# A change to a kernel

A Trainium2 kernel in Tile. Each change is traced through the code before it is run; then its result is given, and at the end why.

## The inputs

From the reference program:

~~~python
D_MODEL = 1024
BATCH = 1
SEQ = 256
DEPTH = 2
GRID_W = 64
CTX_LEN = 256
HEAD_DIM = 64
A_Q_HEADS = 16
A_KV_HEADS = 4
A_GROUP = A_Q_HEADS // A_KV_HEADS
WINDOW = 128
BLOCK = 128
B_HEADS = D_MODEL // (2 * HEAD_DIM)
N_EXPERTS = 16
N_GROUPS = 4
GROUP_SIZE = N_EXPERTS // N_GROUPS
TOP_K = 2
GROUP_SCORE_K = 2
D_EXPERT = D_MODEL // 2
ROPE_THETA = 10000.0
N_A_LAYERS = (DEPTH + 1) // 2
N_B_LAYERS = DEPTH // 2
DEEPNORM_ALPHA = (2 * DEPTH) ** 0.25
DEEPNORM_BETA = (8 * DEPTH) ** -0.25
LN_EPS = 1e-6
SUBLN_EPS = 1e-5
NEG_INF = -1e30
ATTN_SCALE = HEAD_DIM ** -0.5
kernel_name = "hybrid_swa_diffattn_sharedrouter_moe_dit"
F32 = jnp.float32
_drawn_inputs = setup_inputs
def setup_inputs(seed: int = 0) -> dict:
    key = jax.random.key(seed)
    ks = jax.random.split(key, 22)
    def nrm(k, shape, scale):
        return jax.random.normal(k, shape, F32) * scale
    D = D_MODEL
    qa = A_Q_HEADS * HEAD_DIM
    kva = A_KV_HEADS * HEAD_DIM
    dq = B_HEADS * 2 * HEAD_DIM
    return {
        "x": nrm(ks[0], (BATCH, SEQ, D), 1.0),
        "c": nrm(ks[1], (BATCH, D), 1.0),
        "ctx": nrm(ks[2], (BATCH, CTX_LEN, D), 1.0),
        "c_ctx": nrm(ks[3], (D,), 1.0),
        "w_ada": nrm(ks[4], (DEPTH, D, 6 * D), 0.5 * D ** -0.5),
        "b_ada": nrm(ks[5], (DEPTH, 6 * D), 0.02),
        "wqkv_a": nrm(ks[6], (N_A_LAYERS, D, qa + 2 * kva), D ** -0.5),
        "wo_a": nrm(ks[7], (N_A_LAYERS, qa, D), qa ** -0.5 * DEEPNORM_BETA),
        "sink_a": nrm(ks[8], (N_A_LAYERS, A_Q_HEADS), 0.5),
        "wqkv_b": nrm(ks[9], (N_B_LAYERS, D, 3 * dq), D ** -0.5),
        "wo_b": nrm(ks[10], (N_B_LAYERS, dq, D), dq ** -0.5 * DEEPNORM_BETA),
        "lambda_b": nrm(ks[11], (N_B_LAYERS, 4, HEAD_DIM), 0.1),
        "subln_b": 1.0 + nrm(ks[12], (N_B_LAYERS, 2 * HEAD_DIM), 0.02),
        "ln_attn_g": 1.0 + nrm(ks[13], (DEPTH, D), 0.02),
        "ln_attn_b": nrm(ks[14], (DEPTH, D), 0.02),
        "ln_ffn_g": 1.0 + nrm(ks[15], (DEPTH, D), 0.02),
        "ln_ffn_b": nrm(ks[16], (DEPTH, D), 0.02),
        "w_router": nrm(ks[17], (D, N_EXPERTS), D ** -0.5),
        "router_bias": nrm(ks[18], (N_EXPERTS,), 0.01),
        "w_gate": nrm(ks[19], (DEPTH, N_EXPERTS, D, D_EXPERT), D ** -0.5),
        "w_up": nrm(ks[20], (DEPTH, N_EXPERTS, D, D_EXPERT), D ** -0.5),
        "w_down": nrm(ks[21], (DEPTH, N_EXPERTS, D_EXPERT, D), D_EXPERT ** -0.5 * DEEPNORM_BETA),
    }
def setup_inputs(seed=0):
    import zlib
    import numpy as np
    out = dict(_drawn_inputs(seed))
    spreads = {}
    factors = {'b_ada': 3.048,
     'sink_a': 43.319,
     'lambda_b': 5.329,
     'subln_b': 113.424,
     'router_bias': 2.817}
    for name, (base, spread) in spreads.items():
        noise = np.random.default_rng([zlib.crc32(name.encode()), seed]).standard_normal(out[name].shape)
        drawn = base * np.exp(spread * noise) if base else spread * noise
        out[name] = __import__('jax').numpy.asarray(drawn.astype(out[name].dtype))
    for name, factor in factors.items():
        out[name] = (out[name] * factor).astype(out[name].dtype)
    return out
~~~

## The kernel

This version passes the check below. Parts that the changes do not touch are left out, as marked.

~~~python
import math
from contextlib import ExitStack
import concourse.bass as bass
import concourse.tile as tile
from concourse import mybir
from concourse.bass import ds
from concourse._compat import with_exitstack
FT = mybir.dt.float32
I32 = mybir.dt.int32
AF = mybir.ActivationFunctionType
OP = mybir.AluOpType
AX = mybir.AxisListType
D = 1024
NT = 4
ALPHA = 4.0 ** 0.25
LAM_INIT = 0.8 - 0.6 * math.exp(-0.3)
NEG = -1e30
BIG = 65536.0
SCALE = 0.125
C_ID, C_TRI, C_ONE, C_M0, C_M1 = 0, 128, 256, 384, 512
C_SEL = 640
C_HALF = 642
C_V = 643
C_E512 = 651
C_L = 667
# ... lines 26 to 29 left out
C_COS = 956
C_SIN = 1084
C_LOW = 1212
C_QM2 = 1340
NCON = 1341
NPAR = 561
@with_exitstack
def backbone(ctx: ExitStack, tc: tile.TileContext, xin, cv, consts, params, w_ada, lnrows, wqkv_a, wo_a,
             wqkv_b, wo_b, w_gu, w_dn, out, dbg=None):
    nc = tc.nc
    RING, WMIX, WMOE = 5, 2, 2
    keep = ctx.enter_context(tc.tile_pool(name="keep", bufs=1))
    ring = ctx.enter_context(tc.tile_pool(name="ring", bufs=RING))
    psum = ctx.enter_context(tc.tile_pool(name="psum", bufs=2, space=bass.MemoryType.PSUM))
    small = ctx.enter_context(tc.tile_pool(name="small", bufs=4))
    BANKS = {"acc": 2, "sc": 4, "tp": 2}
    def bank(tag="acc"):
        return psum.tile([128, 512], FT, tag=tag, name=tag, bufs=BANKS[tag])
    def show(name, ap):
        if dbg is not None and name in dbg:
            nc.gpsimd.dma_start(dbg[name], ap)
    stream = []
    for s in (2, 0, 3, 1):
        stream.append(("ada", 0, s))
    stream.append(("qkva", 2))
    rest = [("ada", 0, s) for s in (4, 5, 6, 7, 8, 9, 10, 11)] + [("ada", 1, s) for s in (2, 3, 0, 1, 4, 5, 6, 7, 8, 9, 10, 11)]
    stream += rest[:4] + [("qkva", 0)] + rest[4:8] + [("qkva", 1)] + rest[8:]
    stream += [("woa", 0), ("woa", 1)]
    ORDER = [list(range(16)), list(range(15, -1, -1))]
    def experts(l):
        r = []
        for e in ORDER[l]:
            r += [("gu", l, e, 0), ("gu", l, e, 1), ("dn", l, e)]
        return r
    stream += experts(0)
    for s in (2, 3, 4, 5, 0, 1):
        stream.append(("qkvb", s))
    stream += [("wob", 0), ("wob", 1)]
    stream += experts(1)
    where = {"ada": w_ada, "qkva": wqkv_a, "woa": wo_a, "gu": w_gu, "dn": w_dn, "qkvb": wqkv_b, "wob": wo_b}
    ready = {}
    state = {"next": 0, "routed": False, "used": None}
    pools = [[ring, RING, len(stream), None]]
    lent = {}
    def pump(most=99):
        while state["next"] < len(stream) and most > 0:
            for p in pools:
                if p[1] and state["next"] < p[2]:
                    break
            else:
                return
            most -= 1
            p[1] -= 1
            key = stream[state["next"]]
            src = where[key[0]]
            for i in key[1:]:
                src = src[i]
            t = p[0].tile([128, 4096], FT, tag="w", name="w")
            if key[0] in ("gu", "dn") and key[1] == 1 and state["routed"]:
                if state["used"] != key[2]:
                    state["used"] = key[2]
                    state["n"] = nc.values_load(nch[1][0:1, key[2]:key[2] + 1], min_val=0, max_val=16,
                                                engines=[mybir.EngineType.SP])
                nc.sync.dma_start(t, src, cond=state["n"] > 0)
            else:
                nc.sync.dma_start(t, src)
            ready[key] = t
            lent[key] = p
            state["next"] += 1
    def weight(*key):
        return ready[key]
    def done(*key):
        del ready[key]
        lent.pop(key)[1] += 1
        pump()
    def widen(name, n, last):
        cm = tc.tile_pool(name=name, bufs=n, side="right")
        pools.append([cm.__enter__(), n, stream.index(last) + 1, cm])
        pump()
    def narrow():
        while len(pools) > 1:
            pools.pop()[3].__exit__(None, None, None)
    con = keep.tile([128, NCON], FT, name="con")
    tmp = tc.tile_pool(name="start", bufs=1)
    start = tmp.__enter__()
    cvr = start.tile([16, 128], FT, name="cvr")
# ... lines 116 to 118 left out
    X = keep.tile([128, NT, D], FT, name="X")
    nc.gpsimd.dma_start(X, xin.rearrange("(t p) d -> p t d", p=128))
    pump()
    par = keep.tile([128, NPAR], FT, name="par")
# ... lines 123 to 133 left out
    mhalf = keep.tile([128, 1], FT, name="mhalf")
# ... lines 135 to 138 left out
    modc = keep.tile([128, 2, 2, 48], FT, name="modc")
    cst = keep.tile([128, 8, 32], FT, name="cst")
    nc.vector.memset(cst, 0.0)
    sl = start.tile([16, 128], FT, name="sl")
# ... lines 143 to 148 left out
    lam = keep.tile([128, 8], FT, name="lam")
    lscr = start.tile([128, 64], FT, name="lscr")
# ... lines 151 to 157 left out
    subg = keep.tile([128, 1], FT, name="subg")
    nc.vector.tensor_scalar(subg, colt[:, 128:129], 1.0 - LAM_INIT, None, op0=OP.mult)
    tmp.__exit__(None, None, None)
    def ada(P, l, s):
        w = weight("ada", l, s).rearrange("p (k n) -> p k n", k=8)
        ps = bank()
        for k in range(8):
            c = k % 4
            nc.tensor.matmul(ps[32 * c:32 * c + 32, :], cst[:, k, :], w[:, k, :], start=k < 4, stop=k >= 4,
                             tile_position=(0, 32 * c))
        done("ada", l, s)
        tmp = P.tile([128, 512], FT, name="adat", bufs=1)
        nc.scalar.activation(tmp, ps, AF.Copy)
        p2 = bank()
        for j in range(4):
            nc.tensor.matmul(p2[:, 2 * j:2 * j + 2], tmp[:, 128 * j:128 * j + 128], con[:, C_SEL:C_SEL + 2],
                             start=True, stop=True)
        b = colt[:, 48 * l + 4 * s:48 * l + 4 * s + 4]
        for z in range(2):
            nc.vector.tensor_add(modc[:, l, z, 4 * s:4 * s + 4], p2[:, z:8:2], b)
    def mod_rows(l):
# ... lines 179 to 183 left out
        bt = small.tile([128, 2, 8], FT, name="bt", bufs=1)
# ... lines 185 to 189 left out
        mr = small.tile([96, 128], FT, name="mr", bufs=1)
        nc.vector.tensor_copy(mr, pt[:96, :128])
        nc.gpsimd.dma_start(modD[l], mr)
    def row_bcast(pool, l, v, z, name):
        t = pool.tile([128, D], FT, name=name, bufs=1)
        src = modD[l][48 * z + 8 * v:48 * z + 8 * v + 8, :].rearrange("a b -> (a b)")
        nc.gpsimd.dma_start(t, src[None, :].to_broadcast([128, D]))
        return t
    def mod_bcast(H, l, z):
        return [row_bcast(H, l, v, z, f"h{i}") for i, v in enumerate((2, 4, 3))]
    def first_rows(H, l):
        return mod_bcast(H, l, 0) + [ln_bcast(H, l, 0, "h3")]
    def features(H):
        t = [H.tile([128, D], FT, name=f"h{i}") for i in range(4)]
        return [t[c // 2][:, 512 * (c % 2):512 * (c % 2) + 512] for c in range(8)]
    def ln_bcast(pool, l, i, name):
        t = pool.tile([128, D], FT, name=name, bufs=1)
        nc.gpsimd.dma_start(t, lnrows[l, i:i + 1, :].to_broadcast([128, D]))
        return t
    def transposed(hT):
        for c in range(8):
            pt = bank("tp")
            for t in range(NT):
                nc.tensor.transpose(pt[:, 128 * t:128 * t + 128], X[:, t, 128 * c:128 * c + 128], ident)
            if c % 2:
                nc.vector.tensor_copy(hT[c], pt)
            else:
                nc.scalar.activation(hT[c], pt, AF.Copy)
    def modulate(hT, l, c0, c1):
        sc = small.tile([128, 2, 8], FT, name="sc1", bufs=2)
        nc.vector.tensor_scalar(sc[:, :, c0:c1], modc[:, l, :, 8 + c0:8 + c1], 1.0, None, op0=OP.add)
        for c in range(c0, c1):
            for z in range(2):
                h = hT[c][:, 256 * z:256 * z + 256]
                nc.vector.tensor_scalar(h, h, sc[:, z, c:c + 1], modc[:, l, z, c:c + 1], op0=OP.mult, op1=OP.add)
    def project(ps, hT, w, t):
        for k in range(8):
            nc.tensor.matmul(ps, hT[k][:, 128 * t:128 * t + 128], w[:, k, :], start=k == 0, stop=k == 7)
    def rope(pool, ps, dst, t, nh, dup=1):
        cos = con[:, C_COS + 64 * t:C_COS + 64 * t + 64]
        sin = con[:, C_SIN + 64 * t:C_SIN + 64 * t + 64].rearrange("p (r b d) -> p r b d", r=2, b=2)
        t1 = pool.tile([128, 512], FT, name="rt1", bufs=2)
        t2 = pool.tile([128, 512], FT, name="rt2", bufs=1)
# ... lines 233 to 246 left out
    def rstd_of(var, eps, n, pool=small):
        r = pool.tile([128, n], FT, name="rstd")
        nc.vector.tensor_scalar(r, var, eps, None, op0=OP.add)
        r2 = pool.tile([128, n], FT, name="rstd2")
        nc.gpsimd.tensor_tensor(r2, r, mhalf.to_broadcast([128, n]), op=OP.pow)
        return r2
    def normed(pool, tt):
        st = small.tile([128, 2, 6], FT, name="bst")
        for i in range(2):
            nc.vector.bn_stats(st[:, i, :], tt[:, 512 * i:512 * i + 512])
        mv = small.tile([128, 2], FT, name="bmv")
        nc.vector.bn_aggr(mv, st.rearrange("p a b -> p (a b)"))
        r = rstd_of(mv[:, 1:2], 1e-6, 1)
        nc.vector.tensor_scalar(tt, tt, mv[:, 0:1], r, op0=OP.subtract, op1=OP.mult)
    def attention_a(P, H, hT, qT):
        kz = P.tile([128, 4, 512], FT, name="kz", bufs=1)
        va = P.tile([128, NT, 256], FT, name="va", bufs=1)
# ... lines 264 to 266 left out
        def next_ada(n=1):
            for _ in range(n):
                if todo:
                    _, l, s = todo.pop(0)
                    ada(P, l, s)
                    if s == 11:
                        mod_rows(l)
        w = weight("qkva", 2).rearrange("p (k n) -> p k n", k=8)
        for t in range(NT):
# ... lines 276 to 280 left out
            kd = P.tile([128, 256], FT, name="kd", bufs=2)
# ... lines 282 to 292 left out
        def queries(s, t):
# ... lines 294 to 298 left out
            q = P.tile([128, 512], FT, name="q", bufs=2)
# ... lines 300 to 310 left out
        live = {}
        def scores(c, t, i):
            k0, nk = (0, 512) if t < 2 else (256, 256)
            kv = 2 * c + i
            if i == 0:
                live[c, t] = small.tile([128, 2, 4], FT, name="rp"), {}
            mx = small.tile([128, 4], FT, name="mx")
# ... lines 318 to 328 left out
            nm = small.tile([128, 4], FT, name="nm")
            sk = nsink[:, 4 * kv:4 * kv + 4]
            nc.vector.scalar_tensor_tensor(nm, mx, -SCALE, sk, op0=OP.mult, op1=OP.min)
            dm = small.tile([128, 3, 4], FT, name="dm")
            nc.vector.tensor_sub(dm[:, 0], nm, sk)
            prs = []
            for g in range(4):
                pr = P.tile([128, 512], FT, name="pr", bufs=8)
# ... lines 337 to 343 left out
        def values(c, t, i):
# ... lines 345 to 348 left out
            for kc in range(nkc):
# ... lines 350 to 352 left out
                pT = P.tile([128, 512], FT, name="pT", bufs=8)
# ... lines 354 to 361 left out
            rB = P.tile([128, 4, 2, 64], FT, name="rB", bufs=1)
# ... lines 363 to 366 left out
            rT = P.tile([128, 512], FT, name="q", bufs=2)
# ... lines 368 to 389 left out
    def attention_b(P, H, hT, oT):
        kT = P.tile([128, 8, 512], FT, name="kT", bufs=1)
        vb = P.tile([128, NT, D], FT, name="vb", bufs=1)
        qz = P.tile([128, 8, 2, 128], FT, name="qz", bufs=1)
        nc.gpsimd.memset(qz[64:128, :, 0, :], 0.0)
        nc.gpsimd.memset(qz[0:64, :, 1, :], 0.0)
        for s in range(2):
            w = weight("qkvb", 2 + s).rearrange("p (k n) -> p k n", k=8)
            for t in range(NT):
# ... lines 399 to 402 left out
                q = P.tile([128, 512], FT, name="q", bufs=2)
# ... lines 404 to 419 left out
        for t in range(2):
            for s in range(2):
# ... lines 422 to 426 left out
                q = P.tile([128, 512], FT, name="q", bufs=2)
# ... lines 428 to 437 left out
            def scores(h):
                mx = small.tile([128, 2], FT, name="mxb")
                den = small.tile([128, 2], FT, name="denb")
                nm = small.tile([128, 2], FT, name="nmb")
                prs = []
                for m in range(2):
# ... lines 444 to 447 left out
                    pr = P.tile([128, 512], FT, name="pr", bufs=4)
                    nc.scalar.activation(pr, ps, AF.Exp, bias=nm[:, m:m + 1], scale=SCALE, accum_out=den[:, m:m + 1])
                    prs.append(pr)
                cf = small.tile([128, 2], FT, name="cfb")
                if h % 4 == 0:
                    live["po"] = bank()
                    live["dd"] = small.tile([128, 4], FT, name="dd")
# ... lines 455 to 459 left out
            def values(h):
# ... lines 461 to 465 left out
                aT = P.tile([128, 512], FT, name="pT", bufs=3)
# ... lines 467 to 472 left out
                od = P.tile([128, 4, 128], FT, name="od", bufs=2)
                nc.vector.tensor_tensor(od, po.rearrange("p (h d) -> p h d", h=4),
                                        dd[:, :, None].to_broadcast([128, 4, 128]), op=OP.mult)
                sq = P.tile([128, 128], FT, name="sq", bufs=1)
                ss = small.tile([128, 4], FT, name="ss")
                for j in range(4):
                    nc.scalar.activation(sq, od[:, j, :], AF.Square, accum_out=ss[:, j:j + 1])
                ms = small.tile([128, 4], FT, name="ms")
# ... lines 481 to 494 left out
    gates = [keep.tile([128, 2, NT], FT, name="gates")] * 2
    ixx = [keep.tile([128, 128], I32, name="ixx")] * 2
    ixy = [keep.tile([128, 128], I32, name="ixy")] * 2
    ixz = [keep.tile([128, 128], I32, name="ixz")] * 2
    nch = [keep.tile([128, 16], I32, name="nch")] * 2
    def mix_out(P, H, l, oT, name, nt, rows):
# ... lines 501 to 503 left out
        R = Router(P, l, nt)
        stats = {}
        def attended(t):
# ... lines 507 to 509 left out
            st = small.tile([128, 2, 6], FT, name="bst")
            for n in range(2):
# ... lines 512 to 518 left out
                tm = P.tile([128, 512], FT, name="tm", bufs=2)
# ... lines 520 to 526 left out
            mv = small.tile([128, 2], FT, name="bmv")
            nc.vector.bn_aggr(mv, st.rearrange("p a b -> p (a b)"))
            r = rstd_of(mv[:, 1:2], 1e-6, 1)
            nm = small.tile([128, 1], FT, name="nmr")
# ... lines 531 to 533 left out
        def normalise(t):
            r, nm, a2, b2 = stats.pop(t)
            x = X[:, t, :]
            nc.scalar.activation(x, x, AF.Identity, scale=r, bias=nm)
            h2 = P.tile([128, D], FT, name="h2", bufs=2)
            for eng, q in ((nc.vector, slice(0, 512)), (nc.gpsimd, slice(512, 1024))):
                eng.tensor_mul(h2[:, q], x[:, q], a2[:, q])
                eng.tensor_add(h2[:, q], h2[:, q], b2[:, q])
            nc.scalar.dma_start(x2D[l][256 * t:256 * t + 256, :].rearrange("(p s) d -> p (s d)", s=2), h2)
            nc.gpsimd.tensor_mul(x, x, g)
            nc.gpsimd.tensor_add(x, x, b)
# ... lines 545 to 554 left out
    class Router:
        def __init__(self, P, l, nt):
            self.P, self.l, self.nt = P, l, nt
            self.sel = P.tile([128, nt, 16], FT, name="r_sel", bufs=1)
            self.s = P.tile([128, nt, 16], FT, name="r_s", bufs=1)
            self.lists = bank("sc")
            self.w = P.tile([128, nt // 2, 8, 32], FT, name="r_w", bufs=1)
            self.c = P.tile([128, nt // 2, 32], FT, name="r_c", bufs=1)
# ... lines 563 to 572 left out
        def sm(self, shape, name, dt=FT, bufs=1):
            return self.P.tile([128] + shape, dt, name="r_" + name, bufs=bufs)
        def ranks(self, v, n, name):
            vj = v[:, :, None, :].to_broadcast([128, n, 4, 4])
            vi = v[:, :, :, None].to_broadcast([128, n, 4, 4])
            L = con[:, C_L:C_L + 16].rearrange("p (i j) -> p i j", i=4)
# ... lines 579 to 585 left out
            nc.vector.tensor_reduce(r, gt, op=OP.add, axis=AX.X)
            return r
        def turn(self, t, n):
            z = t // 2
            hr = self.P.tile([128, 4, 128], FT, name="hr", bufs=2)
            pt = bank("tp")
            for j in range(4):
                nc.tensor.transpose(pt[:, 128 * j:128 * j + 128], X[:, t, 512 * n + 128 * j:512 * n + 128 * j + 128], ident)
            nc.scalar.activation(hr, pt.rearrange("p (j k) -> p j k", j=4), AF.Copy)
            if n == 0:
                self.logits[t] = bank("sc")
            pl = self.logits[t]
            for j in range(4):
                nc.tensor.matmul(pl[:, :16], hr[:, j, :], self.w[:, z, 4 * n + j, 0:16], start=n == 0 and j == 0,
                                 stop=n == 1 and j == 3)
            if n == 0:
                return
            r, o = self.off.pop(t)
            nc.vector.scalar_tensor_tensor(self.s[:, t], pl[:, :16], r, o, op0=OP.mult, op1=OP.add)
            nc.scalar.activation(self.s[:, t], self.s[:, t], AF.Sigmoid)
        def scaled(self, t, r, nm):
            z = t // 2
            o = self.sm([16], "off", bufs=2)
            nc.vector.scalar_tensor_tensor(o, self.c[:, z, 0:16], nm, self.c[:, z, 16:32], op0=OP.mult, op1=OP.add)
            self.off[t] = r, o
        def route(self, ts):
            P, l, sm = self.P, self.l, self.sm
            n, t0, t1 = len(ts), ts[0], ts[-1] + 1
            N = f"{n}"
# ... lines 615 to 632 left out
            nc.vector.tensor_add(sel[:, t0:t1], selk[:, 0], selk[:, 1])
            pos = bank("sc")
            for i, t in enumerate(ts):
                pp = pos[:, 16 * i:16 * i + 16]
                nc.tensor.matmul(pp, tri, sel[:, t, :], start=True, stop=t == 0)
                for u in range(t):
                    nc.tensor.matmul(pp, ones, sel[:, u, :], start=False, stop=u == t - 1)
            addr = sm([n, 16], "addr" + N)
            nc.vector.tensor_add(addr, pos[:, :16 * n].rearrange("p (t e) -> p t e", t=n),
                                 con[:, None, C_E512:C_E512 + 16].to_broadcast([128, n, 16]))
            aw = sm([2, n, 16], "aw" + N)
            nc.vector.tensor_mul(aw, selk, addr[:, None].to_broadcast([128, 2, n, 16]))
            ai = sm([2, n], "ai" + N, I32)
            with nc.allow_low_precision("whole numbers below 8192"):
                nc.vector.tensor_reduce(ai, aw, op=OP.add, axis=AX.X)
            rc = sm([2, 2, n], "rc" + N, I32)
            nc.vector.tensor_scalar(rc[:, 0], ai, 6, None, op0=OP.arith_shift_right)
            nc.vector.tensor_scalar(rc[:, 1], ai, 63, None, op0=OP.bitwise_and)
            rcf = sm([2, 2, n], "rcf" + N)
            nc.vector.tensor_copy(rcf, rc)
            for i, t in enumerate(ts):
                for k in range(2):
                    oh = sm([2, 128], "oh", bufs=2)
# ... lines 656 to 658 left out
                    nc.vector.tensor_scalar(oh[:, 1], con[:, C_I128:C_I128 + 128], rcf[:, 0, k, i:i + 1],
                                            con[:, v:v + 1], op0=OP.is_equal, op1=OP.mult)
                    nc.tensor.matmul(self.lists[:, :128], oh[:, 0], oh[:, 1], start=t == 0 and k == 0,
                                     stop=t == self.nt - 1 and k == 1)
            self.last = ts, selk
        def weights(self, ts, selk):
            sm, n = self.sm, len(ts)
            N = f"{n}"
# ... lines 667 to 676 left out
        def finish(self):
# ... lines 678 to 680 left out
            nc.vector.tensor_scalar(emp, pl, 0.0, BIG, op0=OP.is_equal, op1=OP.mult)
            nc.vector.scalar_tensor_tensor(ixy[l], pl, con[:, C_HM1:C_HM1 + 1], emp, op0=OP.add, op1=OP.add)
            nc.vector.tensor_scalar(ixx[l], ixy[l], 2, 1, op0=OP.arith_shift_right, op1=OP.logical_shift_left)
            nc.vector.tensor_scalar(ixx[l], ixx[l], half, None, op0=OP.add)
            pcount = bank("sc")
            for t in range(nt):
                nc.tensor.matmul(pcount[:, :16], ones, self.sel[:, t, :], start=t == 0, stop=t == nt - 1)
# ... lines 688 to 693 left out
            nc.vector.tensor_reduce(ncf, cc, op=OP.add, axis=AX.X)
            nc.vector.tensor_copy(nch[l], ncf)
            pls = self.sm([128], "pls", bufs=1)
            nc.vector.tensor_copy(pls, pl)
            pz = bank("sc")
            nc.tensor.matmul(pz[:, :128], con[:, C_LOW:C_LOW + 128], pls, start=True, stop=True)
            emz = self.sm([128], "emp", bufs=1)
            nc.vector.tensor_scalar(emz, pz[:, :128], 0.0, BIG, op0=OP.is_equal, op1=OP.mult)
            zz = self.sm([128], "zz", bufs=1)
            nc.vector.tensor_scalar(zz, pz[:, :128], 2.0, con[:, C_QM2:C_QM2 + 1], op0=OP.mult, op1=OP.add)
            nc.vector.tensor_add(ixz[l], zz, emz)
            self.weights(*self.last)
    def moe(P, H, l):
        ntok = 512 // (l + 1)
        N0, N1, AHEAD0, AHEAD1 = 4, 3, 3, 2
        order = ORDER[l]
        bufs = [None] * 8
        for i in range(4):
            b = H.tile([128, D], FT, name=f"h{i}")
            nc.vector.memset(b, 0.0)
            bufs[i], bufs[4 + i] = b[:, :512], b[:, 512:]
        scat = []
        def gather(dst, ix):
            nc.gpsimd.indirect_dma_start(
                out=dst, out_offset=None, in_=x2D[l], in_offset=bass.IndirectOffsetOnAxis(ap=ix, axis=0),
                bounds_check=2 * ntok - 1, oob_is_err=False)
        fixed = {"xT": P.tile([128, 4, 128], FT, name="xT1", bufs=1), "sg": P.tile([128, 256], FT, name="sg1", bufs=1),
                 "hT": P.tile([128, 256], FT, name="hT1", bufs=1), "y": P.tile([128, 512], FT, name="y1", bufs=1)}
        def load_x(xg, xT):
            px = bank("tp")
            for kk in range(4):
                nc.tensor.transpose(px[:, 128 * kk:128 * kk + 128], xg[:, 128 * kk:128 * kk + 128], ident)
            nc.vector.tensor_copy(xT, px.rearrange("p (k s) -> p k s", k=4))
            return xT
        def act(ph, sg, n):
            nc.scalar.activation(sg[:, :n], ph[:, 0:n], AF.Silu)
            nc.vector.tensor_mul(sg[:, :n], ph[:, n:2 * n], sg[:, :n])
            return sg
        def gate_up(xT, wg, sg):
            ph = bank()
            for hf in range(2):
                w = wg[hf].rearrange("p (k f n) -> p k f n", k=4, f=2)
                for kk in range(4):
                    for f in range(2):
                        nc.tensor.matmul(ph[64 * f:64 * f + 64, :], xT[:, kk, 64 * hf:64 * hf + 64], w[:, kk, f, :],
                                         start=hf == 0 and kk == 0, stop=hf == 1 and kk == 3, tile_position=(0, 64 * f))
            return act(ph, sg, 256)
        def turn(hh, hT, n=2):
            pt = bank("tp")
            for j in range(n):
                nc.tensor.transpose(pt[:, 128 * j:128 * j + 128], hh[:, 128 * j:128 * j + 128], ident)
            nc.vector.tensor_copy(hT[:, :128 * n], pt[:, :128 * n])
            return hT
        def scatter(y, dst, ix, inside=False):
            i = nc.gpsimd.indirect_dma_start(
                out=dst, out_offset=bass.IndirectOffsetOnAxis(ap=ix, axis=0), in_=y, in_offset=None,
                bounds_check=dst.shape[0] - 1, oob_is_err=False)
            if not inside:
                for j in scat:
                    tc.declare_no_dep(i.ins, j.ins, reason="every row has one writer")
                scat.append(i)
        def down(hT, wd, ix, y, inside=False):
            w = wd.rearrange("p (j d) -> p j d", j=4)
            py = bank("sc")
            for f in range(2):
                for j in range(2):
                    for dh in range(2):
                        nc.tensor.matmul(py[64 * dh:64 * dh + 64, :], hT[:, 128 * j + 64 * f:128 * j + 64 * f + 64],
                                         w[:, 2 * f + j, 512 * dh:512 * dh + 512], start=f == 0 and j == 0,
                                         stop=f == 1 and j == 1, tile_position=(0, 64 * dh))
            nc.scalar.activation(y, py, AF.Copy)
            scatter(y, yD[l], ix, inside)
        def gate_up32(xT, wg, sg):
            ph = bank()
            for hf in range(2):
                w = wg[hf].rearrange("p (k f g b n) -> p k f b g n", k=4, f=2, g=2, b=2)
                for kk in range(4):
                    for f in range(4):
                        nc.tensor.matmul(ph[32 * f:32 * f + 32, :256].rearrange("p (g n) -> p g n", g=2),
                                         xT[:, kk, 64 * hf:64 * hf + 32], w[:, kk, f // 2, f % 2],
                                         start=hf == 0 and kk == 0, stop=hf == 1 and kk == 3, tile_position=(0, 32 * f))
            return act(ph, sg, 128)
        def down32(hT, wd, ix, y):
            w = wd.rearrange("p (j d) -> p j d", j=4)
            py = bank("sc")
            for f in range(4):
                for q in range(4):
                    nc.tensor.matmul(py[32 * q:32 * q + 32, :256], hT[:, 32 * f:32 * f + 32],
                                     w[:, f, 256 * q:256 * q + 256], start=f == 0, stop=f == 3, tile_position=(0, 32 * q))
            nc.scalar.activation(y[:, :256], py[:, :256], AF.Copy)
            scatter(y[:, :256], yD[l].rearrange("r (h d) -> (r h) d", h=2), ix)
        def col(ix, e, c):
            return ix[:, 8 * e + c:8 * e + c + 1]
        def fetch(i, c):
            if i < 16:
                gather(bufs[N0 + i % N1 if c else i % N0], col(ixx[l], order[i], c))
        for i in range(AHEAD0):
            fetch(i, 0)
            if i < AHEAD1:
                fetch(i, 1)
        widen(f"wide{2 * l + 1}", WMOE, ("dn", l, 15 if l == 0 else 0))
        xT0 = load_x(bufs[0], P.tile([128, 4, 128], FT, name="xT", bufs=2))
        for i, e in enumerate(order):
            fetch(i + AHEAD0, 0)
            fetch(i + AHEAD1, 1)
            wg = [weight("gu", l, e, h) for h in range(2)]
            wd = weight("dn", l, e)
            n = nc.values_load(nch[l][0:1, e:e + 1], min_val=0, max_val=16)
            sg = P.tile([128, 256], FT, name="sg", bufs=1)
            hT = P.tile([128, 256], FT, name="hT", bufs=1)
            y = P.tile([128, 512], FT, name="y", bufs=2)
            xT = xT0
            if i < 15:
                xT0 = P.tile([128, 4, 128], FT, name="xT", bufs=2)
            def ahead():
                if i < 15:
                    load_x(bufs[(i + 1) % N0], xT0)
            def expert():
                with tc.If(n > 1) as big:
                    h0 = gate_up(xT, wg, sg)
                    ahead()
                    turn(h0, hT)
                    with tc.If(n > 2) as two:
                        x1 = load_x(bufs[N0 + i % N1], fixed["xT"])
                        with tc.If(n > 3) as four:
                            h1 = gate_up(x1, wg, fixed["sg"])
                            down(hT, wd, col(ixy[l], e, 0), y)
                            down(turn(h1, fixed["hT"]), wd, col(ixy[l], e, 1), fixed["y"])
                            with tc.If(n > 4):
                                gather(bufs[7], col(ixx[l], e, 2))
                                h2 = gate_up(load_x(bufs[7], fixed["xT"]), wg, fixed["sg"])
                                down(turn(h2, fixed["hT"]), wd, col(ixy[l], e, 2), fixed["y"])
                                with tc.If(n > 6):
                                    with tc.For_i(3, (n + 1) // 2, 1) as c:
                                        ic = P.tile([128, 2], I32, name="ic", bufs=1)
                                        nc.vector.tensor_copy(ic[:, 0:1], ixx[l][:, ds(c + 8 * e, 1)])
                                        nc.vector.tensor_copy(ic[:, 1:2], ixy[l][:, ds(c + 8 * e, 1)])
                                        gather(bufs[7], ic[:, 0:1])
                                        h2 = gate_up(load_x(bufs[7], fixed["xT"]), wg, fixed["sg"])
                                        down(turn(h2, fixed["hT"]), wd, ic[:, 1:2], fixed["y"], inside=True)
                        with four.Else():
                            h1 = gate_up32(x1, wg, fixed["sg"])
                            down(hT, wd, col(ixy[l], e, 0), y)
                            down32(turn(h1, fixed["hT"], 1), wd, col(ixz[l], e, 1), fixed["y"])
                    with two.Else():
                        down(hT, wd, col(ixy[l], e, 0), y)
                with big.Else():
                    h0 = gate_up32(xT, wg, sg)
                    ahead()
                    down32(turn(h0, hT, 1), wd, col(ixz[l], e, 0), y)
            if l:
                with tc.If(n > 0) as any_:
                    expert()
                with any_.Else():
                    ahead()
            else:
                expert()
            done("gu", l, e, 0)
            done("gu", l, e, 1)
            done("dn", l, e)
    def combine(P, l, nt, hT=None):
        g2 = [row_bcast(P, l, 5, z, f"g2_{z}") for z in range(nt // 2)]
        g = ln_bcast(P, l, 2, "lng2")
        b = ln_bcast(P, l, 3, "lnb2")
        if hT is not None:
            cm = P.tile([128, 2, 2, 8], FT, name="cm", bufs=1)
            sc = P.tile([128, 2, 8], FT, name="sc", bufs=1)
            m = modc[:, 1]
            nc.vector.tensor_scalar(sc, m[:, :, 8:16], 1.0, None, op0=OP.add)
            nc.vector.tensor_mul(cm[:, 0], sc, ffg[:, None, :].to_broadcast([128, 2, 8]))
            nc.vector.tensor_mul(sc, sc, ffb[:, None, :].to_broadcast([128, 2, 8]))
            nc.vector.tensor_add(cm[:, 1], sc, m[:, :, 0:8])
        for t in range(nt):
            z = t // 2
            Y = P.tile([128, 2, D], FT, name="Y", bufs=2)
            nc.scalar.dma_start(Y.rearrange("p k d -> p (k d)"),
                                yD[l][512 * t:512 * t + 512, :].rearrange("(p s) d -> p (s d)", s=4))
            tt = P.tile([128, D], FT, name="tt2", bufs=2)
            nc.scalar.activation(tt, Y[:, 0], AF.Copy, scale=gates[l][:, 0, t:t + 1])
            nc.vector.scalar_tensor_tensor(tt, Y[:, 1], gates[l][:, 1, t:t + 1], tt, op0=OP.mult, op1=OP.add)
            nc.vector.tensor_mul(tt, tt, g2[z])
            nc.vector.scalar_tensor_tensor(tt, X[:, t, :], ALPHA, tt, op0=OP.mult, op1=OP.add)
            normed(P, tt)
            if hT is not None:
                for q in range(2):
                    pt = bank("tp")
                    for j in range(4):
                        nc.tensor.transpose(pt[:, 128 * j:128 * j + 128], tt[:, 512 * q + 128 * j:512 * q + 128 * j + 128], ident)
                    for j in range(4):
                        c = 4 * q + j
                        dst = hT[c][:, 128 * t:128 * t + 128]
                        src = pt[:, 128 * j:128 * j + 128]
                        if q:
                            nc.scalar.activation(dst, src, AF.Identity, scale=cm[:, 0, z, c:c + 1], bias=cm[:, 1, z, c:c + 1])
                        else:
                            nc.vector.tensor_scalar(dst, src, cm[:, 0, z, c:c + 1], cm[:, 1, z, c:c + 1],
                                                    op0=OP.mult, op1=OP.add)
            if l == 0 and z == 1:
                continue
            nc.gpsimd.tensor_mul(X[:, t, :], tt, g)
            nc.gpsimd.tensor_add(X[:, t, :], X[:, t, :], b)
            if l == 1:
                nc.sync.dma_start(out[128 * t:128 * t + 128, :], X[:, t, :])
    with tc.tile_pool(name="hpool0", bufs=1) as H:
        with tc.tile_pool(name="opool0", bufs=1) as O:
            oT = O.tile([128, 8, 512], FT, name="oT")
            with tc.tile_pool(name="atta", bufs=1) as P:
# ... lines 901 to 907 left out
            show("oT", oT)
            widen("wide0", WMIX, ("dn", 0, 15))
            with tc.tile_pool(name="mixa", bufs=1) as P:
                mix_out(P, H, 0, oT, "woa", NT, rows)
        show("x1", X)
        show("g0", gates[0])
        show("n0", nch[0])
        show("ixx0", ixx[0])
        show("ixy0", ixy[0])
        with tc.tile_pool(name="moe0", bufs=1) as P:
            moe(P, H, 0)
    narrow()
    with tc.tile_pool(name="hpool1", bufs=1) as H:
        hT = features(H)
        with tc.tile_pool(name="comb0", bufs=1) as P:
            combine(P, 0, NT, hT)
        show("x2", X)
        with tc.tile_pool(name="opool1", bufs=1) as O:
            oT = O.tile([128, 8, 256], FT, name="oT1")
            with tc.tile_pool(name="attb", bufs=1, reuse_waits="tile") as P:
                rows = attention_b(P, H, hT, oT)
            show("oT1", oT)
            widen("wide2", WMIX, ("dn", 1, 0))
            with tc.tile_pool(name="mixb", bufs=1) as P:
                mix_out(P, H, 1, oT, "wob", 2, rows)
        show("x3", X)
        state["routed"] = True
        with tc.tile_pool(name="moe1", bufs=1) as P:
            moe(P, H, 1)
    narrow()
    with tc.tile_pool(name="comb1", bufs=1) as P:
        combine(P, 1, 2)
def _consts():
    import numpy as np
    f = np.float32
    c = np.zeros((128, NCON), f)
# ... lines 944 to 969 left out
    for t in range(2):
        c[:, C_COS + 64 * t:C_COS + 64 * t + 64] = cos[128 * t:128 * t + 128]
        c[:, C_SIN + 64 * t:C_SIN + 64 * t + 64] = sin[128 * t:128 * t + 128]
    return c
def _layout(x, c, ctx, c_ctx, w_ada, b_ada, wqkv_a, wo_a, sink_a, wqkv_b, wo_b, lambda_b, subln_b,
            ln_attn_g, ln_attn_b, ln_ffn_g, ln_ffn_b, w_router, router_bias, w_gate, w_up, w_down):
    import numpy as np
    def slices(w):
        k, n = w.shape
        return w.reshape(k // 128, 128, n // 512, 512).transpose(2, 1, 0, 3).reshape(n // 512, 128, 4096)
    def rows(v):
        return np.broadcast_to(v.reshape(1, -1), (128, v.size))
# ... lines 982 to 998 left out
    gu = np.concatenate([w_gate.reshape(2, 16, 2, 4, 128, 2, 256), w_up.reshape(2, 16, 2, 4, 128, 2, 256)], -1)
# ... lines 1000 to 1002 left out
def kernel(**inputs):
    import numpy as np
    import concourse.bacc as bacc
    from concourse.bass_utils import run_bass_kernel_spmd
    arrays = _layout(**{n: np.asarray(v) for n, v in inputs.items()})
    nc = bacc.Bacc("TRN2", target_bir_lowering=False, num_devices=1)
    args = [nc.dram_tensor("in_" + n, a.shape, mybir.dt.from_np(a.dtype), kind="ExternalInput").ap() for n, a in arrays.items()]
    out = nc.dram_tensor("out", (256, 1024), FT, kind="ExternalOutput").ap()
    with tile.TileContext(nc) as tc:
        backbone(tc, *args, out)
    r = run_bass_kernel_spmd(nc, [{"in_" + n: a for n, a in arrays.items()}], core_ids=[0])
    return r.results[0]["out"].reshape(1, 256, 1024)
~~~

## The check

Each version is built for the chip and then run in the instruction-level simulator with its race detector on. The run must end, and the outputs must be finite and agree with the reference within bounds. A version can fail by a data race, a semaphore race, a deadlock, NaN or inf, wrong values, a read of memory that it has not written, or a refusal by the build. The simulator fills memory that was never written with NaN and refuses most reads of bytes that still belong to an earlier tile. Tile gives a tile its slot at its first write; tiles of one tag take their slots in the order in which the code first writes them, while other ready work may be reordered; a deadlock over slots is found when the kernel is built.

## Change 1, to the kernel above

~~~diff
--- before.py
+++ after.py
@@ -58,9 +58,11 @@
     ORDER = [list(range(16)), list(range(15, -1, -1))]
     def experts(l):
         r = []
-        for e in ORDER[l]:
-            r += [("gu", l, e, 0), ("gu", l, e, 1), ("dn", l, e)]
-        return r
+        for i, e in enumerate(ORDER[l]):
+            r += [("gu", l, e, 0), ("gu", l, e, 1)]
+            if i:
+                r.append(("dn", l, ORDER[l][i - 1]))
+        return r + [("dn", l, ORDER[l][15])]
     stream += experts(0)
     for s in (2, 3, 4, 5, 0, 1):
         stream.append(("qkvb", s))
@@ -68,7 +70,8 @@
     stream += experts(1)
     where = {"ada": w_ada, "qkva": wqkv_a, "woa": wo_a, "gu": w_gu, "dn": w_dn, "qkvb": wqkv_b, "wob": wo_b}
     ready = {}
-    state = {"next": 0, "routed": False, "used": None}
+    state = {"next": 0, "routed": False}
+    used = {}
     pools = [[ring, RING, len(stream), None]]
     lent = {}
     def pump(most=99):
@@ -86,11 +89,10 @@
                 src = src[i]
             t = p[0].tile([128, 4096], FT, tag="w", name="w")
             if key[0] in ("gu", "dn") and key[1] == 1 and state["routed"]:
-                if state["used"] != key[2]:
-                    state["used"] = key[2]
-                    state["n"] = nc.values_load(nch[1][0:1, key[2]:key[2] + 1], min_val=0, max_val=16,
-                                                engines=[mybir.EngineType.SP])
-                nc.sync.dma_start(t, src, cond=state["n"] > 0)
+                e = key[2]
+                if e not in used:
+                    used[e] = nc.values_load(nch[1][0:1, e:e + 1], min_val=0, max_val=16, engines=[mybir.EngineType.SP])
+                nc.sync.dma_start(t, src, cond=used[e] > 0)
             else:
                 nc.sync.dma_start(t, src)
             ready[key] = t
@@ -710,40 +712,35 @@
         bufs = [None] * 8
         for i in range(4):
             b = H.tile([128, D], FT, name=f"h{i}")
-            nc.vector.memset(b, 0.0)
             bufs[i], bufs[4 + i] = b[:, :512], b[:, 512:]
         scat = []
         def gather(dst, ix):
             nc.gpsimd.indirect_dma_start(
                 out=dst, out_offset=None, in_=x2D[l], in_offset=bass.IndirectOffsetOnAxis(ap=ix, axis=0),
                 bounds_check=2 * ntok - 1, oob_is_err=False)
-        fixed = {"xT": P.tile([128, 4, 128], FT, name="xT1", bufs=1), "sg": P.tile([128, 256], FT, name="sg1", bufs=1),
-                 "hT": P.tile([128, 256], FT, name="hT1", bufs=1), "y": P.tile([128, 512], FT, name="y1", bufs=1)}
         def load_x(xg, xT):
             px = bank("tp")
             for kk in range(4):
                 nc.tensor.transpose(px[:, 128 * kk:128 * kk + 128], xg[:, 128 * kk:128 * kk + 128], ident)
             nc.vector.tensor_copy(xT, px.rearrange("p (k s) -> p k s", k=4))
-            return xT
         def act(ph, sg, n):
             nc.scalar.activation(sg[:, :n], ph[:, 0:n], AF.Silu)
             nc.vector.tensor_mul(sg[:, :n], ph[:, n:2 * n], sg[:, :n])
-            return sg
-        def gate_up(xT, wg, sg):
-            ph = bank()
+        def gate_up(ph, xT, wg, sg, between=None):
             for hf in range(2):
                 w = wg[hf].rearrange("p (k f n) -> p k f n", k=4, f=2)
                 for kk in range(4):
                     for f in range(2):
                         nc.tensor.matmul(ph[64 * f:64 * f + 64, :], xT[:, kk, 64 * hf:64 * hf + 64], w[:, kk, f, :],
                                          start=hf == 0 and kk == 0, stop=hf == 1 and kk == 3, tile_position=(0, 64 * f))
-            return act(ph, sg, 256)
+                if between and hf == 0:
+                    between()
+            act(ph, sg, 256)
         def turn(hh, hT, n=2):
             pt = bank("tp")
             for j in range(n):
                 nc.tensor.transpose(pt[:, 128 * j:128 * j + 128], hh[:, 128 * j:128 * j + 128], ident)
             nc.vector.tensor_copy(hT[:, :128 * n], pt[:, :128 * n])
-            return hT
         def scatter(y, dst, ix, inside=False):
             i = nc.gpsimd.indirect_dma_start(
                 out=dst, out_offset=bass.IndirectOffsetOnAxis(ap=ix, axis=0), in_=y, in_offset=None,
@@ -752,9 +749,8 @@
                 for j in scat:
                     tc.declare_no_dep(i.ins, j.ins, reason="every row has one writer")
                 scat.append(i)
-        def down(hT, wd, ix, y, inside=False):
+        def down(py, hT, wd, ix, y, inside=False):
             w = wd.rearrange("p (j d) -> p j d", j=4)
-            py = bank("sc")
             for f in range(2):
                 for j in range(2):
                     for dh in range(2):
@@ -763,8 +759,7 @@
                                          stop=f == 1 and j == 1, tile_position=(0, 64 * dh))
             nc.scalar.activation(y, py, AF.Copy)
             scatter(y, yD[l], ix, inside)
-        def gate_up32(xT, wg, sg):
-            ph = bank()
+        def gate_up32(ph, xT, wg, sg, between=None):
             for hf in range(2):
                 w = wg[hf].rearrange("p (k f g b n) -> p k f b g n", k=4, f=2, g=2, b=2)
                 for kk in range(4):
@@ -772,10 +767,11 @@
                         nc.tensor.matmul(ph[32 * f:32 * f + 32, :256].rearrange("p (g n) -> p g n", g=2),
                                          xT[:, kk, 64 * hf:64 * hf + 32], w[:, kk, f // 2, f % 2],
                                          start=hf == 0 and kk == 0, stop=hf == 1 and kk == 3, tile_position=(0, 32 * f))
-            return act(ph, sg, 128)
-        def down32(hT, wd, ix, y):
+                if between and hf == 0:
+                    between()
+            act(ph, sg, 128)
+        def down32(py, hT, wd, ix, y):
             w = wd.rearrange("p (j d) -> p j d", j=4)
-            py = bank("sc")
             for f in range(4):
                 for q in range(4):
                     nc.tensor.matmul(py[32 * q:32 * q + 32, :256], hT[:, 32 * f:32 * f + 32],
@@ -792,65 +788,109 @@
             if i < AHEAD1:
                 fetch(i, 1)
         widen(f"wide{2 * l + 1}", WMOE, ("dn", l, 15 if l == 0 else 0))
-        xT0 = load_x(bufs[0], P.tile([128, 4, 128], FT, name="xT", bufs=2))
+        xT0 = [P.tile([128, 4, 128], FT, name="xT", bufs=2)]
+        load_x(bufs[0], xT0[0])
+        x1 = P.tile([128, 4, 128], FT, name="x1", bufs=1)
+        hT0 = P.tile([128, 256], FT, name="hT0", bufs=1)
+        hT1 = P.tile([128, 256], FT, name="hT1", bufs=1)
+        sg0 = P.tile([128, 256], FT, name="sg0", bufs=1)
+        y1 = P.tile([128, 512], FT, name="y1", bufs=1)
+        nc.vector.memset(sg0, 0.0)
+        n, sg1 = {}, {}
+        def first(i):
+            e = order[i]
+            wg = [weight("gu", l, e, h) for h in range(2)]
+            xT = xT0[0]
+            if i < 15:
+                xT0[0] = P.tile([128, 4, 128], FT, name="xT", bufs=2)
+            sg1[i] = P.tile([128, 256], FT, name="sg1", bufs=2)
+            p0, p1 = bank("acc"), bank("sc")
+            def last():
+                if i:
+                    turn(sg0, hT0)
+            def ahead():
+                if i < 15:
+                    load_x(bufs[(i + 1) % N0], xT0[0])
+            def far():
+                wd = weight("dn", l, e)
+                flat = xT.rearrange("p k s -> p (k s)")
+                sg, hT = flat[:, 0:256], flat[:, 256:512]
+                def chunk(ix, iy, inside):
+                    gather(bufs[7], ix)
+                    load_x(bufs[7], x1)
+                    gate_up(p1, x1, wg, sg)
+                    turn(sg, hT)
+                    down(p0, hT, wd, iy, y1, inside)
+                chunk(col(ixx[l], e, 2), col(ixy[l], e, 2), False)
+                with tc.If(n[i] > 6):
+                    with tc.For_i(3, (n[i] + 1) // 2, 1) as c:
+                        ic = P.tile([128, 2], I32, name="ic", bufs=1)
+                        nc.vector.tensor_copy(ic[:, 0:1], ixx[l][:, ds(c + 8 * e, 1)])
+                        nc.vector.tensor_copy(ic[:, 1:2], ixy[l][:, ds(c + 8 * e, 1)])
+                        chunk(ic[:, 0:1], ic[:, 1:2], True)
+            def both():
+                last()
+                load_x(bufs[N0 + i % N1], x1)
+            def work():
+                with tc.If(n[i] > 2) as two:
+                    gate_up(p0, xT, wg, sg0, both)
+                    ahead()
+                    with tc.If(n[i] > 3) as four:
+                        gate_up(p1, x1, wg, sg1[i])
+                        with tc.If(n[i] > 4):
+                            far()
+                    with four.Else():
+                        gate_up32(p1, x1, wg, sg1[i])
+                with two.Else():
+                    with tc.If(n[i] > 1) as one:
+                        gate_up(p0, xT, wg, sg0, last)
+                        ahead()
+                    with one.Else():
+                        gate_up32(p0, xT, wg, sg0, last)
+                        ahead()
+            if l:
+                with tc.If(n[i] > 0) as any_:
+                    work()
+                with any_.Else():
+                    last()
+                    ahead()
+            else:
+                work()
+            done("gu", l, e, 0)
+            done("gu", l, e, 1)
+        def second(i):
+            e = order[i]
+            wd = weight("dn", l, e)
+            y0 = P.tile([128, 512], FT, name="y", bufs=2)
+            p0, p1 = bank("sc"), bank("sc")
+            def work():
+                with tc.If(n[i] > 2) as two:
+                    turn(sg1[i], hT1)
+                    down(p0, hT0, wd, col(ixy[l], e, 0), y0)
+                    with tc.If(n[i] > 3) as four:
+                        down(p1, hT1, wd, col(ixy[l], e, 1), y1)
+                    with four.Else():
+                        down32(p1, hT1, wd, col(ixz[l], e, 1), y1)
+                with two.Else():
+                    with tc.If(n[i] > 1) as one:
+                        down(p0, hT0, wd, col(ixy[l], e, 0), y0)
+                    with one.Else():
+                        down32(p0, hT0, wd, col(ixz[l], e, 0), y0)
+            if l:
+                with tc.If(n[i] > 0):
+                    work()
+            else:
+                work()
+            done("dn", l, e)
         for i, e in enumerate(order):
             fetch(i + AHEAD0, 0)
             fetch(i + AHEAD1, 1)
-            wg = [weight("gu", l, e, h) for h in range(2)]
-            wd = weight("dn", l, e)
-            n = nc.values_load(nch[l][0:1, e:e + 1], min_val=0, max_val=16)
-            sg = P.tile([128, 256], FT, name="sg", bufs=1)
-            hT = P.tile([128, 256], FT, name="hT", bufs=1)
-            y = P.tile([128, 512], FT, name="y", bufs=2)
-            xT = xT0
-            if i < 15:
-                xT0 = P.tile([128, 4, 128], FT, name="xT", bufs=2)
-            def ahead():
-                if i < 15:
-                    load_x(bufs[(i + 1) % N0], xT0)
-            def expert():
-                with tc.If(n > 1) as big:
-                    h0 = gate_up(xT, wg, sg)
-                    ahead()
-                    turn(h0, hT)
-                    with tc.If(n > 2) as two:
-                        x1 = load_x(bufs[N0 + i % N1], fixed["xT"])
-                        with tc.If(n > 3) as four:
-                            h1 = gate_up(x1, wg, fixed["sg"])
-                            down(hT, wd, col(ixy[l], e, 0), y)
-                            down(turn(h1, fixed["hT"]), wd, col(ixy[l], e, 1), fixed["y"])
-                            with tc.If(n > 4):
-                                gather(bufs[7], col(ixx[l], e, 2))
-                                h2 = gate_up(load_x(bufs[7], fixed["xT"]), wg, fixed["sg"])
-                                down(turn(h2, fixed["hT"]), wd, col(ixy[l], e, 2), fixed["y"])
-                                with tc.If(n > 6):
-                                    with tc.For_i(3, (n + 1) // 2, 1) as c:
-                                        ic = P.tile([128, 2], I32, name="ic", bufs=1)
-                                        nc.vector.tensor_copy(ic[:, 0:1], ixx[l][:, ds(c + 8 * e, 1)])
-                                        nc.vector.tensor_copy(ic[:, 1:2], ixy[l][:, ds(c + 8 * e, 1)])
-                                        gather(bufs[7], ic[:, 0:1])
-                                        h2 = gate_up(load_x(bufs[7], fixed["xT"]), wg, fixed["sg"])
-                                        down(turn(h2, fixed["hT"]), wd, ic[:, 1:2], fixed["y"], inside=True)
-                        with four.Else():
-                            h1 = gate_up32(x1, wg, fixed["sg"])
-                            down(hT, wd, col(ixy[l], e, 0), y)
-                            down32(turn(h1, fixed["hT"], 1), wd, col(ixz[l], e, 1), fixed["y"])
-                    with two.Else():
-                        down(hT, wd, col(ixy[l], e, 0), y)
-                with big.Else():
-                    h0 = gate_up32(xT, wg, sg)
-                    ahead()
-                    down32(turn(h0, hT, 1), wd, col(ixz[l], e, 0), y)
-            if l:
-                with tc.If(n > 0) as any_:
-                    expert()
-                with any_.Else():
-                    ahead()
-            else:
-                expert()
-            done("gu", l, e, 0)
-            done("gu", l, e, 1)
-            done("dn", l, e)
+            n[i] = nc.values_load(nch[l][0:1, e:e + 1], min_val=0, max_val=16)
+            first(i)
+            if i:
+                second(i - 1)
+        turn(sg0, hT0)
+        second(15)
     def combine(P, l, nt, hT=None):
         g2 = [row_bcast(P, l, 5, z, f"g2_{z}") for z in range(nt // 2)]
         g = ln_bcast(P, l, 2, "lng2")
~~~

### Trace

1. The hunks, in order.
- `experts`: `("dn", l, e)` moves behind the next expert's two `gu` keys; touches the order of tag `w` slots.
- `state`/`used`: one `values_load` per expert on SP, cached in `used`.
- `moe` head: `nc.vector.memset(b, 0.0)` on `h0..h3` is removed; `fixed` is removed.
- `gate_up`, `gate_up32`, `down`, `down32`: the PSUM bank becomes an argument, and a `between` hook runs after `hf == 0`.
- New tiles: `x1`, `hT0`, `hT1`, `sg0`, `y1` (bufs 1), `sg1` (bufs 2), and `memset(sg0, 0.0)`.
- The loop splits into `first(i)` (banks `acc`, `sc`) and `second(i - 1)` (two `sc`); `far()` calls `weight("dn", l, e)` inside `first`.

2. Does `weight("dn", l, e)` in `far()` find its key while tracing? Both branches of each `tc.If` are traced, so the lookup happens for every expert. Name experts by position. The stream is g0a g0b g1a g1b d0 g2a g2b d1 g3a g3b d2 and so on.
- Credits: ring 5. `widen("wide0", WMIX, ...)` adds 2, and `narrow()` comes only after `moe`. `widen(f"wide{2*l+1}", WMOE, ...)` adds 2 more. The total is 9.
- `first(0)` needs d0, item 5. Outstanding after the `widen`: g0a to g3a.
- `first(1)` needs d1; outstanding are g1a g1b d0 g2a g2b d1 g3a g3b d2.
- `first(2)`: after three more `done` calls, d1 g2a g2b g3a g3b d2 g4a g4b d3; d2 is present.
- In general `first(i)` needs six items, d(i-1) g(i)a g(i)b g(i+1)a g(i+1)b d(i), and six is below 9.
- The `last` key `("dn", l, 15 if l == 0 else 0)` is still the final expert item.
Every lookup succeeds, and each slot reused was returned by a `done` traced earlier.

3. The conditional loads of layer 1. `used[e]` reads `nch[1]` only once `state["routed"]` is set, after `mix_out`. A weight is skipped when the count is 0, and both `first` and `second` guard `work()` with `tc.If(n[i] > 0)`. A skipped weight is therefore unread. Sixteen cached SP values match the sixteen loads made before; the dict `n` extends each value's life by one trip only.

4. The removed memset: who writes `bufs` before the first read? The tiles are new: `b = H.tile([128, D], FT, name=f"h{i}")`, with `bufs[i], bufs[4 + i] = b[:, :512], b[:, 512:]`. With the memset gone, the only writer is `gather`, an indirect DMA with `bounds_check=2 * ntok - 1, oob_is_err=False`. For `l = 0`, `ntok = 512` and the bound is 1023.

5. The indices come from `finish`:
- `nc.vector.tensor_scalar(emp, pl, 0.0, BIG, op0=OP.is_equal, op1=OP.mult)` gives 65536 where a list entry is empty.
- `ixy = (pl + con[C_HM1]) + emp` is then about 65536.
- `ixx = (ixy >> 2) << 1`, plus `half`, is about 32768, far above 1023.
An empty entry is out of bounds and raises no error. The same marker keeps `scatter` from writing `yD` for empty entries, which only works if such rows are skipped. So a gather leaves the partitions of empty entries unwritten.

6. Are there empty entries at first use? `rc[:, 0] = ai >> 6` and `rc[:, 1] = ai & 63` with a stride of 512 per expert give 8 chunks of 64 tokens; each column of 128 partitions holds 64 tokens in two halves. Layer 0 routes 512 tokens × `TOP_K` 2 = 1024 assignments over 16 experts, a mean of 64. The prologue issues:
- `fetch(0,0)`, `fetch(1,0)`, `fetch(2,0)` into `bufs[0..2]`;
- `fetch(0,1)`, `fetch(1,1)` into `bufs[4]`, `bufs[5]`;
- trip 0 adds `fetch(3,0)` into `bufs[3]` and `fetch(2,1)` into `bufs[6]`.
Chunk 0 is full only with at least 64 tokens. Chunk 1 is full only with at least 128.

7. The reads. `load_x(bufs[0], xT0[0])` runs unconditionally: `nc.tensor.transpose(px[...], xg[:, 128*kk:128*kk+128], ident)` reads all 128 partitions. `ahead()` does the same for `bufs[1]`, `bufs[2]`, `bufs[3]` in trips 0 to 2, and `both()` for `bufs[N0 + i % N1]` when `n[i] > 2`.
- With units of 32 tokens, as `gate_up32` and `max_val=16` imply, expert 0 with fewer than 64 tokens leaves holes in `bufs[0]`, read before the loop.
- With 65 to 127 tokens, `bufs[0]` is full, but `both()` reads `bufs[4]` with holes in trip 0.
- With 129 to 191 tokens, `far()` reads `bufs[7]` with holes.
Only a count that is an exact multiple of 64 escapes, and it would have to hold for each of the first experts. Layer 1 has a mean of 32 and repeats the hazard.

8. What do the holes hold? Pool `H` has `bufs=1`, so tag `h0` has one slot. `mod_bcast` allocates `f"h{i}"` for i = 0..2 and `first_rows` allocates `"h3"` in the same pool, and `features` does likewise. These earlier tiles filled all 128 × 1024 elements with finite values. The calls for layer 0 are in lines left out, but `rows` from that pool feeds `mix_out`. The holes therefore still belong to an earlier tile, and the simulator refuses such a read. The values themselves would be harmless: after the transpose a partition becomes a token column, which feeds only output rows that `scatter` skips. The memset had been the write that gave the whole slot to the new tile.

9. `sg0` and `hT0`. `last()` in `first(i)` turns expert i-1's `sg0` after `hf == 0` and before `act` overwrites it; `second(i-1)` follows and reads `hT0`. `turn` uses `n=2`, reading 256 columns, while `gate_up32` writes 128; `memset(sg0, 0.0)` covers the rest. `down32` reads `hT[:, 0:128]` only. The `any_.Else()` branch keeps `last()`, and `turn(sg0, hT0)` precedes `second(15)`. The data flow is right.

10. `sg1[i]` has no memset. `second` runs `turn(sg1[i], hT1)` over 256 columns whenever `n[i] > 2`. At `n == 3`, `gate_up32(p1, x1, wg, sg1[i])` wrote only `sg[:, :128]`; the earlier code used `turn(h1, fixed["hT"], 1)` there. Columns 128 to 255 are unwritten under that tile. An expert with 65 to 96 tokens is likely at a mean of 64. This is a second unwritten read, met at the earliest in `second(0)`, after trip 1's `first`.

11. PSUM. `between()` uses `tp` banks, so the open group in `p0` keeps its bits. Per the Trainium skill, "PSUM — Partial Sum Buffer", a first-flag matmul clears bits only in its own bank and quadrants; the `f` groups use distinct quadrants. `sc` has 4 slots against 3 per trip; two `tp` banks in `both()` fit `BANKS["tp"] = 2`, each copied out before reuse. In `far()`, `p0` and `p1` restart with `start`, and `flat` overwrites `xT` after its last read in `gate_up(p0, ...)`.

12. Space in `P`: before, 2+1+1+2 fixed, plus 4+1+1+4, gives 16 KiB; now 4+2+1+1+1+2+2+4 gives 17 KiB. Growth is 1 KiB and the total cannot be formed.

13. Weighing. The build has no fault shown by the printed lines; the 1 KiB growth and register lifetimes leave a small chance of refusal. At run time the first fault is the transpose in `load_x` reading partitions of `bufs` that the bounds-checked gather skipped, before or during trip 0, on every schedule. The half-written `sg1` follows. Both are reads of bytes the tile never wrote, and the run is expected to stop there.

Verdict before the run: it reads memory that it has not written, or goes out of bounds (chance of passing: 4 in 100).

### Result

The version passed the check.

## Why change 1 passed

A near version deadlocked:

~~~text
DeadlockException: Deadlock detected!
Tile sc_2595 (needed by I-2585, BassTileConditionalBlock from kernel.py::840) is waiting for a slot of tag 'sc' (without tag= or offset=, a tile's tag is its name) of pool 'psum' (bufs=4); only 1 of that tag's slots is held (by sc_2534), but this control-flow block can't start until as many are free as its body uses.
If the tiles on a line above must be live at the same time, raise bufs= for their tag or give some of them another tag.
  line 1051, in kernel: with tile.TileContext(nc) as tc:
~~~

From that version to this one:

~~~diff
--- before.py
+++ after.py
@@ -59,7 +59,9 @@
     def experts(l):
         r = []
-        for e in ORDER[l]:
-            r += [("gu", l, e, 0), ("gu", l, e, 1), ("dn", l, e)]
-        return r
+        for i, e in enumerate(ORDER[l]):
+            r += [("gu", l, e, 0), ("gu", l, e, 1)]
+            if i:
+                r.append(("dn", l, ORDER[l][i - 1]))
+        return r + [("dn", l, ORDER[l][15])]
     stream += experts(0)
     for s in (2, 3, 4, 5, 0, 1):
@@ -69,5 +71,6 @@
     where = {"ada": w_ada, "qkva": wqkv_a, "woa": wo_a, "gu": w_gu, "dn": w_dn, "qkvb": wqkv_b, "wob": wo_b}
     ready = {}
-    state = {"next": 0, "routed": False, "used": None}
+    state = {"next": 0, "routed": False}
+    used = {}
     pools = [[ring, RING, len(stream), None]]
     lent = {}
@@ -87,9 +90,8 @@
             t = p[0].tile([128, 4096], FT, tag="w", name="w")
             if key[0] in ("gu", "dn") and key[1] == 1 and state["routed"]:
-                if state["used"] != key[2]:
-                    state["used"] = key[2]
-                    state["n"] = nc.values_load(nch[1][0:1, key[2]:key[2] + 1], min_val=0, max_val=16,
-                                                engines=[mybir.EngineType.SP])
-                nc.sync.dma_start(t, src, cond=state["n"] > 0)
+                e = key[2]
+                if e not in used:
+                    used[e] = nc.values_load(nch[1][0:1, e:e + 1], min_val=0, max_val=16, engines=[mybir.EngineType.SP])
+                nc.sync.dma_start(t, src, cond=used[e] > 0)
             else:
                 nc.sync.dma_start(t, src)
@@ -817,9 +819,7 @@
                     gather(bufs[7], ix)
                     load_x(bufs[7], x1)
-                    pa = bank("sc")
-                    gate_up(pa, x1, wg, sg)
+                    gate_up(p1, x1, wg, sg)
                     turn(sg, hT)
-                    pb = bank("sc")
-                    down(pb, hT, wd, iy, y1, inside)
+                    down(p0, hT, wd, iy, y1, inside)
                 chunk(col(ixx[l], e, 2), col(ixy[l], e, 2), False)
                 with tc.If(n[i] > 6):
~~~

The tightest place is the `sc` tag. Counted on from the last hunk's header, line 840 of the near version is `with tc.If(n[i] > 4):`. The line before it, `gate_up(p1, x1, wg, sg1[i])`, makes the first write of `p1`, which `first(i)` took with `p0, p1 = bank("acc"), bank("sc")`, so one of the 4 `sc` slots is held when that block starts. The rule comes from the message: a control-flow block "can't start until as many are free as its body uses".

In the near version `chunk` took `pa = bank("sc")` and `pb = bank("sc")` and is traced twice, once directly and once in `For_i`. That makes four `sc` tiles against three free slots. The holder `sc_2534`, numbered below the block's `I-2585`, fits `p1`. Here `gate_up(p1, x1, wg, sg)` and `down(p0, hT, wd, iy, y1, inside)` reuse the outer banks, so the body of that block takes no `sc` slot of its own. The kernel before the change also took `bank("sc")` inside its blocks, but its expert loop held none outside them.

The partial reads stand in the passing version, and their values go unused. Rows skipped by `gather` likely hold finite data from earlier `h0..h3` tiles or, in later trips, from earlier gathers, and each feeds only output rows whose index carries `BIG`. After `gate_up32`, `turn(sg1[i], hT1)` moves 128 stale columns, but `down32` reads only `hT[:, 32 * f:32 * f + 32]` for f below 4. No message shows why the simulator accepted these reads; for the gathers it likely counts the whole `out=dst` as written. That does not cover `sg1`, and nothing printed shows whether an expert with `n[i]` at 3 arose in the run. The chip was not run.

The trace in hindsight. Step 8 went wrong: "The holes therefore still belong to an earlier tile, and the simulator refuses such a read." It assumed that ownership passes only for rows the indirect DMA really moves. `gather` names the whole `bufs` slice as `out=dst`. The same step found the values harmless, which left one unverified rule carrying a 4% forecast.

Step 10's half-written `sg1` is real when `n[i]` is 3, and step 13 ranked it a fault on a like assumption, that the columns `act` leaves out are refused, and without a count that shows `n[i]` at 3. `down32` reading only 128 columns, noted in step 9 for `sg0`, makes its values harmless too.

Step 11's "`sc` has 4 slots against 3 per trip" is counted right but misses the test: slots taken inside the `tc.If` against slots free while `p1` is held.

Step 3's "sixteen" is likely too high, since weights pumped before `state["routed"] = True` load without a `values_load`. With the 7 slots of `ring` and `wide2` filled by then, the old order covers all three weights of two experts and the new order those of one, so the counts are likely fourteen before and fifteen now and do not match.

Step 7's "Only a count that is an exact multiple of 64 escapes" is also too strict: above 192 tokens chunk 2 has filled `bufs[7]` before a later chunk gathers into it. A count of 0, possible in layer 1, is a multiple of 64 and does not escape.

To carry over. When PSUM banks move across a `tc.If` boundary, count per tag the tiles first written anywhere in the body, wherever they were allocated, each traced call included, against `bufs` minus the tiles held when the block starts. The count is likely capped at `bufs`: the passing `tc.If(n[i] > 2)` traces more than two `tp` tiles with 2 slots, so tiles inside a block can share a slot when none is held across it. When a memset ahead of a bounds-checked gather is removed, follow the skipped rows to the output, and treat a simulator refusal as uncertain when the gather names the whole destination.
